# A change to a kernel

A Trainium2 kernel in raw Bass. Each change is traced through the code before it is run; then its result is given, and at the end why.

## The inputs

From the reference program:

~~~python
D_MODEL = 1024
BATCH = 1
SEQ = 256
DEPTH = 1
MLA_HEADS = 8
QK_NOPE_DIM = 64
QK_ROPE_DIM = 32
QK_HEAD_DIM = QK_NOPE_DIM + QK_ROPE_DIM
V_HEAD_DIM = 64
Q_LORA_RANK = 256
KV_LORA_RANK = 128
ROPE_THETA = 10000.0
Q_BLOCK = 128
MLA_OUT = MLA_HEADS * V_HEAD_DIM
MLA_IN = Q_LORA_RANK + KV_LORA_RANK + QK_ROPE_DIM
RWKV_HEADS = 8
RWKV_HEAD_DIM = 64
RWKV_DIM = RWKV_HEADS * RWKV_HEAD_DIM
DECAY_LORA = 64
ICLR_LORA = 64
VRES_LORA = 32
GATE_LORA = 128
RWKV_GN_EPS = 64e-5
RWKV_IN = 3 * RWKV_DIM + DECAY_LORA + ICLR_LORA + GATE_LORA
N_IN = MLA_IN + RWKV_IN
MIX_DIM = MLA_OUT + RWKV_DIM
N_EXPERTS = 32
TOP_K = 4
D_FF_EXPERT = D_MODEL
SWIGLU_LIMIT = 7.0
SWIGLU_ALPHA = 1.702
EXPERT_BLOCK = 128
DEEPNORM_ALPHA = (2 * DEPTH) ** 0.25
DEEPNORM_BETA = (8 * DEPTH) ** -0.25
LN_EPS = 1e-5
RMS_EPS = 1e-6
DEPTH_2 = 2
D_MIX = D_MODEL
HEAD_DIM = 64
FOX_WIDTH = D_MIX // 4
DIL_WIDTH = D_MIX // 4
HGRN_WIDTH = D_MIX // 2
FOX_HEADS = FOX_WIDTH // HEAD_DIM
HGRN_EXPAND = 128
def setup_inputs(seed=0):
    out = dict(first_inputs(seed))
    for name, value in second_inputs(seed + 1).items():
        if name != "x":
            out[name + "_2"] = value
    return out
def setup_inputs(seed=0):
    import zlib
    import numpy as np
    out = dict(_drawn_inputs(seed))
    spreads = {}
    factors = {'q_norm_g': 3.226,
     'kv_norm_g': 3.079,
     'mla_out_g': 2.913,
     'rwkv_w2': 4.918,
     'rwkv_a2': 3.145,
     'rwkv_k_k': 5.948,
     'rwkv_k_a': 5.257,
     'rwkv_gn_g': 4.098,
     'rwkv_gn_b': 4.517,
     'router_b': 3.451,
     'exp_b1': 7.83,
     'exp_b2': 5.177,
     'ffn1_norm_2': 4.718,
     'mix_norm_2': 4.033,
     'hgrn_lower_bounds_2': 32.443,
     'hgrn_out_norm_2': 24.764,
     'ffn2_norm_2': 5.658,
     'final_norm_2': 8.212}
    for name, (base, spread) in spreads.items():
        noise = np.random.default_rng([zlib.crc32(name.encode()), seed]).standard_normal(out[name].shape)
        drawn = base * np.exp(spread * noise) if base else spread * noise
        out[name] = jnp.asarray(drawn.astype(out[name].dtype))
    for name, factor in factors.items():
        out[name] = (out[name] * factor).astype(out[name].dtype)
    return out
~~~

## The kernel

This version passes the check below. Parts that the changes do not touch are left out, as marked.

~~~python
from contextlib import ExitStack
import numpy as np
import concourse.bass as bass
from concourse import mybir
ALU = mybir.AluOpType
ACT = mybir.ActivationFunctionType
F32 = mybir.dt.float32
F32R = mybir.dt.float32r
I32 = mybir.dt.int32
U8 = mybir.dt.uint8
AX_X = mybir.AxisListType.X
P = 128
T = 256
TT = T // P
# ... lines 15 to 18 left out
NOPE, ROPE, VDIM = 64, 32, 64
# ... lines 20 to 22 left out
HP = RW // P
RWT = 14
CH = 64
NCH = T // CH
# ... lines 27 to 30 left out
SLOTS = 64
# ... lines 32 to 51 left out
SCRATCH = 8
# ... lines 53 to 66 left out
def shape_constants():
    i = np.arange(P)
    f = np.float32
    base, rwkv = {}, {}
# ... lines 71 to 93 left out
    base["slot"] = np.tile(np.arange(SLOTS), (P, 1))
    base["rev"] = np.tile(E - np.arange(E), (P, 1))
    inv = (np.float32(10000.0) ** (-np.arange(0, ROPE, 2, dtype=f) / f(ROPE))).astype(f)
    col = np.zeros((P, 1))
# ... lines 98 to 100 left out
    inv = (np.float32(500000.0) ** (-np.arange(0, 16, 2, dtype=f) / f(16))).astype(f)
    col = np.zeros((P, 1))
    for h in range(0, P, 64):
        col[h:h + 8, 0] = inv
        col[h + 8:h + 16, 0] = inv
    base["freq_dil"] = col
    base["half_of"] = (i[:, None] // 32 % 2 == i[None] // 64)
# ... lines 108 to 130 stand in the diff
ROWS_A = [("emb_ln_g", 8), ("emb_ln_b", 8), ("ada_b", 48), ("q_norm_g", 2), ("kv_norm_g", 1), ("mla_out_g", 4),
          ("rwkv_mu", 14), ("rwkv_w0", 4), ("rwkv_a0", 4), ("rwkv_k_k", 4), ("rwkv_k_a", 4), ("rwkv_r_k", 4),
          ("rwkv_gn_g", 4), ("rwkv_gn_b", 4), ("ln1_g", 8)]
ROWS_B = [("ln1_b", 8), ("c", 8), ("ln2_g", 8), ("ln2_b", 8), ("ffn1_norm_2", 16), ("mix_norm_2", 16),
          ("hgrn_lower_bounds_2", 8), ("hgrn_out_norm_2", 8), ("ffn2_norm_2", 16), ("final_norm_2", 8)]
def row_places(rows, base):
    at, out = base, {}
# ... lines 138 to 147 left out
        self.engine, self.sem, self.own, self.count = engine, sem, own, {}
    def tell(self, ins, name):
        self.count[name] = self.count.get(name, 0) + 1
        ins.then_inc(self.sem(name), 1)
    def step(self, ins, name=None):
        name = name or self.own
        self.tell(ins, name)
        self.engine.wait_ge(self.sem(name), self.count[name])
# ... lines 156 to 161 left out
        self.block = self.nc.Block()
        self.block.__enter__()
        return self
    def sem(self, name):
        return self.pool[self.names.setdefault(name, len(self.names))]
# ... lines 167 to 173 left out
def build(nc, A, out, stop=None):
    with ExitStack() as ctx:
        names = {}
        def sb(name, shape, dt=F32, where=ctx, align=32):
            names[name] = names.get(name, 0) + 1
            if names[name] > 1:
                name = f"{name}_{names[name]}"
            return where.enter_context(nc.sbuf_tensor(name, shape, dt, align_bytes=align))
        xT = sb("xT", [P, DC, T])
        hT = sb("hT", [P, DC, T])
        base = sb("base", [P, BASE_N])
# ... lines 185 to 188 left out
        bank = [ctx.enter_context(nc.psum_tensor(f"bank{i}", [P, 512], F32)) for i in range(8)]
        loaded = [ctx.enter_context(nc.semaphore(f"slot_loaded{i}")) for i in range(RING)]
        pool = [ctx.enter_context(nc.semaphore(f"stage{i}")) for i in range(Stage.POOL)]
        loaded2 = [ctx.enter_context(nc.semaphore(f"slot_loaded_2_{i}")) for i in range(RING2)]
        used2 = ctx.enter_context(nc.semaphore("ring_units_used_2"))
        high2 = ctx.enter_context(nc.semaphore("high_parts_made_2"))
        low2 = ctx.enter_context(nc.semaphore("low_parts_made_2"))
        used = ctx.enter_context(nc.semaphore("ring_units_used"))
        used_down = ctx.enter_context(nc.semaphore("down_units_used"))
        loaded_odd = [ctx.enter_context(nc.semaphore(f"odd_slot_loaded{i}")) for i in range(8)]
# ... lines 199 to 201 left out
        ident, ones, heads64 = const("ident"), const("ones"), const("heads64")
        def par(name, c=0, n=1):
            return params[:, AT[name] + c:AT[name] + c + n]
        def slot3(k, c):
            return ring[:, k, :].rearrange("p (c n) -> p c n", c=c)
        def load_unit(sp, kind, n, src, c=None):
# ... lines 208 to 249 left out
        tab = sb("tab", [P, 4, T], where=mla)
        w_uk = sb("w_uk", [P, HEADS * NOPE], where=mla)
        w_uv = sb("w_uv", [P, HEADS * VDIM], where=mla)
# ... lines 253 to 258 stand in the diff
            return ((high[0], rest[0]), (high[1], rest[0]), (high[0], rest[1]))
        def rope_turns(dve, st, pos, freq, ang, turns):
            st.step(nc.vector.tensor_scalar(ang, pos, freq, None, ALU.mult))
            st.step(nc.vector.tensor_scalar(turns, ang, 1.0 / TWO_PI, ROUND, ALU.mult, ALU.add))
            st.step(nc.vector.tensor_scalar(turns, turns, ROUND, None, ALU.subtract))
        def rope_bounds(dve, st, ang, turns, cos, sin):
            for part in (PI_1, PI_2, PI_3):
# ... lines 266 to 271 left out
        with ExitStack() as c1, Stage(nc, pool) as S:
            x_in = ps[:, 0:2 * D // T, :].rearrange("p (a c) t -> p a (c t)", a=TT)
            rows = sb("param_rows", [P, 2, P], where=c1)
# ... lines 275 to 296 left out
            def tile_high(act, n):
# ... lines 298 to 305 left out
                nc.scalar.activation(w_parts[0][:, n % 3, :, :], tile_weights(n), ACT.Copy).then_inc(sem("high_ready"), 1)
            def tile_low(dve, n):
                dve.wait_ge(sem("high_ready"), n + 1)
                nc.vector.tensor_tensor(w_parts[1][:, n % 3, :, :], tile_weights(n), w_parts[0][:, n % 3, :, :].bitcast(F32),
                                        ALU.subtract).then_inc(sem("low_ready"), 1)
            @S.block.sync
            def _(sp):
                sp.dma_start(rows[:, :, :], A["param_rows"].rearrange("(a p) d -> p a d", p=P)).then_inc(sem("rows_loaded"), 16)
                sp.dma_start(base[:, 0:FIRST], A["const_base"][:, 0:FIRST]).then_inc(sem("base_loaded"), 16)
                for a in range(TT):
                    sp.dma_start(x_in[:, a, :], A["x"][0][P * a:P * a + P, :]).then_inc(sem(f"x_loaded{a}"), 16)
                for n in range(ADA_THIRD):
                    load_ada(sp, 0, n)
                for n in range(IN_UNITS):
                    at = 0 if n == 0 else 416 + 256 * (n - 1)
                    load_unit(sp, "in", n, cols8(A["w_in"][0], at), DC)
                    if n == 0:
                        sp.dma_start(base[:, FIRST:BASE_N], A["const_base"][:, FIRST:BASE_N]).then_inc(sem("tables_loaded"), 16)
                        sp.dma_start(posi[turn_rows, :], A["positions"].to_broadcast([P - NOPE, T])).then_inc(sem("tables_loaded"), 16)
                    if n == 2:
                        for c in range(2):
                            sp.dma_start(w_uq[:, c, :, 0:QK], A["w_uq"][0][P * c:P * c + P, :].rearrange("p (h n) -> p h n", n=QK)).then_inc(small, 16)
                        sp.dma_start(w_uk[:, :], A["w_uk"][0]).then_inc(small, 16)
                        sp.dma_start(w_uv[:, :], A["w_uv"][0]).then_inc(small, 16)
# ... lines 330 to 332 left out
            def _(act):
                st = Steps(act, sem, "act_step")
                act.dma_start(w_kv[:, :, :], cols8(A["w_in"][0], QLORA, KVLORA + NOPE)).then_inc(sem("kv_loaded"), 16)
# ... lines 336 to 349 left out
                for n in range(N_TILES):
# ... lines 351 to 375 left out
                    elif n == 11:
                        act.wait_ge(sem("k_rotated"), 1)
                        act.wait_ge(sem("low_ready"), 6)
# ... lines 379 to 454 left out
            def _(pe):
                pe.wait_ge(sem("base_loaded"), 16)
                pe.wait_ge(sem("rows_loaded"), 16)
                nc.tensor.transpose(bank[1][:, 0:N_B], rows[0:N_B, 1, :], ident[0:N_B, 0:N_B]).then_inc(sem("params_turned"), 1)
                nc.tensor.transpose(bank[0][:, 0:N_A], rows[0:N_A, 0, :], ident[0:N_A, 0:N_A]).then_inc(sem("params_turned"), 1)
# ... lines 460 to 473 left out
                    pe.wait_ge(sem("low_ready"), n + 1)
# ... lines 475 to 493 left out
        KEYS = (P, T)
        AT_KEYS = (0, P)
        def attention(n, scale):
# ... lines 497 to 530 left out
            def vector(dve, st, S, mask, dst, after_softening):
# ... lines 532 to 542 left out
                def divide(h):
# ... lines 544 to 546 left out
                    for a in range(TT):
                        part = S.probs[:, b, AT_KEYS[a]:AT_KEYS[a] + KEYS[a]]
# ... lines 549 to 564 left out
            def scalar(act, st, S, after_two):
                sem = S.sem
                def exps(h):
# ... lines 568 to 571 left out
                    for a in range(TT):
                        at = slice(AT_KEYS[a], AT_KEYS[a] + KEYS[a])
                        st.tell(nc.scalar.activation(S.probs[:, b, at], S.masked[:, b, at], ACT.Exp, bias=S.shift[:, b, a:a + 1],
                                                     scale=scale, accum_out=S.den[:, b, a:a + 1]), "probs_ready")
# ... lines 576 to 593 left out
        with ExitStack() as c3, Stage(nc, pool) as S:
# ... lines 595 to 607 left out
            def _(sp):
                sp.dma_start(lora[0:64, :], A["rwkv_w2"][0]).then_inc(recurrence_in, 16)
                sp.dma_start(lora[64:128, :], A["rwkv_a2"][0]).then_inc(recurrence_in, 16)
                sp.dma_start(g2[:, :], A["rwkv_g2"][0]).then_inc(recurrence_in, 16)
# ... lines 612 to 707 left out
        rwkv = block1.enter_context(ExitStack())
        rc = sb("rwkv_const", [P, RWKV_N], where=rwkv)
        alpha_rho = sb("alpha_rho", [P, HP, 2, T], where=rwkv)
        beta = sb("beta", [P, HP, T], where=rwkv)
        gate = sb("gate", [P, HP, T], where=rwkv)
        bonus = sb("bonus", [P, HP, T], where=rwkv)
# ... lines 714 to 719 stand in the diff
        ring_scratch = [ring[:, SCRATCH + j // 2, 1024 * (j % 2):1024 * (j % 2) + 1024] for j in range(8)]
        def rconst(name):
            at, n = RWKV_AT[name]
            return rc[:, at:at + n]
        def flat(ap):
            return ap.rearrange("p a t -> p (a t)")
        with ExitStack() as c4, Stage(nc, pool) as S:
            sem = S.sem
            sig, csum, iclr, e2, e0, e1, kk, sq = ring_scratch
            r, k, v = ps[:, 0:4, :], ps[:, 4:8, :], ps[:, 8:12, :]
            three = lambda ap: ap.rearrange("p (a t) -> p a t", t=T)
# ... lines 731 to 736 stand in the diff
            @S.block.tensor
            def _(pe):
                pe.wait_ge(recurrence_in, 48)
# ... lines 740 to 834 left out
        if stop == "rwkv_prep":
            return
        NS = HP * 2 * TT
# ... lines 838 to 846 stand in the diff
            ta_t = sb("ta_t", [P, HP, T], where=c5)
# ... lines 848 to 855 stand in the diff
                return slice(P * hp + 64 * h2, P * hp + 64 * h2 + 64)
            def tokens(a, ph):
# ... lines 858 to 863 stand in the diff
            @S.block.sync
            def _(sp):
                sp.wait_ge(sem("ta_ready"), 1)
                load_unit(sp, "wo", 0, wo_rows(1), 2)
                for n in range(0, 8, 2):
# ... lines 869 to 884 stand in the diff
                    for hp in (2 * hq, 2 * hq + 1):
                        for a in range(TT):
                            at = 2 * P * (hp % 2) + P * a
                            for h2 in range(2):
                                for ph in range(2):
# ... lines 890 to 908 stand in the diff
                    for a in range(TT):
                        at = CH * (2 * hp + a)
                        for h2 in range(2):
                            for ph in range(2):
# ... lines 913 to 939 stand in the diff
                        s_ = system(h2, hp, a)
                        for ph in range(2):
                            r = half_rows(ph)
# ... lines 943 to 950 stand in the diff
                        at = P * (s_ % 4)
                        for ph in range(2):
                            r = half_rows(ph)
                            nc.tensor.matmul(bank[s_ // 4][r, at:at + 64], inv_t[r, s_, :], nat[r, 0, a, head_cols(h2, hp)], start=True, stop=True)
                        for ph in range(2):
                            r = half_rows(ph)
                            ins = nc.tensor.matmul(bank[s_ // 4][r, at + 64:at + P], inv_t[r, s_, :], a2v[r, s_, :], start=True, stop=True)
# ... lines 958 to 1005 left out
                pe.wait_ge(sem("states_ready"), 2 * (NCH - 1))
# ... lines 1007 to 1026 left out
                for hp in range(HP):
                    for a in range(TT):
# ... lines 1029 to 1034 left out
                        for h2 in range(2):
                            for ph in range(2):
                                r = half_rows(ph)
                                ins = nc.tensor.matmul(bank[6 + ph][half_rows(h2), at:at + CH], nat[r, 3, a, head_cols(h2, hp)],
                                                       a4[r, system(h2, hp, a), :], start=False, stop=True, skip_group_check=True)
                ins.then_inc(sem("o_ready"), 1)
# ... lines 1041 to 1060 stand in the diff
                act.wait_ge(sem("ta_ready"), 1)
                for ph in range(2):
                    st.tell(nc.scalar.activation(chunks(ta_t[:, :, :], ph), bank[4 + ph][:, :].rearrange("p (s t) -> p s t", t=CH), ACT.Copy), "ta_taken")
                act.wait_ge(sem("cleared"), 1)
                act.wait_ge(sem("m_ready"), 1)
                for ph in range(2):
                    for h2 in range(2):
                        rows = half_rows(h2)
# ... lines 1069 to 1072 left out
                for c in range(1, NCH):
                    act.wait_ge(sem("state_ready"), c)
                    for h2 in range(2):
                        rows = half_rows(h2)
                        st.tell(nc.scalar.activation(states[rows, c, :, rows], state[rows, c % 2, :, :], ACT.Copy), "states_ready")
                act.wait_ge(used, UNIT[("ada2", ADA_THIRD - 1)] + 1)
                st.tell(nc.scalar.activation(mod_rows[:, :], bank[2][:, :], ACT.Copy), "mod_rows_ready")
                act.wait_ge(sem("o_ready"), 1)
                nc.scalar.activation(chunks(hT[:, 4:8, :], 0), bank[6][:, :].rearrange("p (s t) -> p s t", t=CH), ACT.Copy)
            @S.block.vector
# ... lines 1083 to 1127 stand in the diff
                dve.wait_ge(sem("n_ready"), 1)
                for c in range(NCH - 1):
                    if c:
                        dve.wait_ge(sem("m_state"), c)
# ... lines 1132 to 1148 left out
        with ExitStack() as c6, Stage(nc, pool) as S:
# ... lines 1150 to 1155 left out
            def _(sp):
                for n in (1, 2):
                    load_unit(sp, "wo", n, wo_rows(n + 1), 2)
# ... lines 1159 to 1184 left out
            def _(act):
                for j in range(2):
                    act.wait_ge(sem("centered"), j + 1)
                    nc.scalar.activation(square_pairs[j], pairs[j], ACT.Square).then_inc(sem("squares"), 1)
                for j in range(2):
                    act.wait_ge(sem("vars"), j + 1)
                    nc.scalar.activation(square_pairs[j], bank[6 + j][:, :], ACT.Sqrt, bias=64e-5, scale=1.0 / 64).then_inc(sem("roots"), 1)
            @S.block.vector
            def _(dve):
                st = Steps(dve, sem, "dve_step")
                for j in range(2):
                    dve.wait_ge(sem("means"), j + 1)
                    st.tell(nc.vector.scalar_tensor_tensor(pairs[j], bank[4 + j][:, :], -1.0 / 64, pairs[j], ALU.mult, ALU.add), "centered")
                for j in range(2):
                    dve.wait_ge(sem("squares"), j + 1)
                    st.step(nc.vector.tensor_tensor(pairs[j], pairs[j], flat(gate[:, 2 * j:2 * j + 2, :]), ALU.mult))
                for j in range(2):
                    dve.wait_ge(sem("roots"), j + 1)
                    st.step(nc.vector.reciprocal(square_pairs[j], square_pairs[j]))
                    st.step(nc.vector.tensor_tensor(pairs[j], pairs[j], square_pairs[j], ALU.mult))
                    nc.vector.tensor_tensor(pairs[j], pairs[j], flat(bonus[:, 2 * j:2 * j + 2, :]), ALU.add)
# ... lines 1206 to 1209 left out
        def layer_norm(S, x, root, sq, banks, total=None):
            sem = S.sem
            mean, var = bank[banks[0]][:, 0:T], bank[banks[1]][:, 0:T]
            def tensor(pe):
# ... lines 1214 to 1216 left out
                else:
                    for c in range(DC):
                        pe.wait_ge(sem("x_ready"), c + 1)
# ... lines 1220 to 1226 left out
            def scalar(act):
# ... lines 1228 to 1231 left out
                nc.scalar.activation(root, var, ACT.Sqrt, bias=1e-5, scale=1.0 / D).then_inc(sem("root_ready"), 1)
# ... lines 1233 to 1250 left out
        with ExitStack() as c7, Stage(nc, pool) as S:
# ... lines 1252 to 1274 left out
            def _(sp):
                sp.wait_ge(sem("b_loaded"), 128)
                for k in range(0, 8, 2):
                    sp.dma_start(ring_odd[:, k:k + 2, :], up_rows(1, k)).then_inc(loaded_odd[k], 16)
                for n in (2, 3, 0, 1):
                    if 8 + n in WO_SLOTS:
                        sp.wait_ge(used, UNIT[("wo", WO_SLOTS.index(8 + n))] + 1)
                    sp.dma_start(slot3(8 + n, 2), A["exp_w2"][0, 0, T * n:T * n + T, :].rearrange("(p x) n -> p x n", x=2)
                                 ).then_inc(loaded[8 + n], 16)
# ... lines 1284 to 1327 left out
            def _(act):
                act.dma_start(w_r[:, :, :], A["router_w"][0].rearrange("(c p) e -> p c e", p=P)).then_inc(sem("router_loaded"), 16)
                act.dma_start(b_r[:, :], A["router_b"].to_broadcast([P, E])).then_inc(sem("router_loaded"), 16)
# ... lines 1331 to 1694 left out
        levels = prods[:, 0:NLEV * P]
        rope2 = sb("rope2", [P, 2, T])
        lower = sb("lower", [P, 2, 4])
# ... lines 1698 to 1843 left out
        def opening(S, f):
# ... lines 1845 to 1856 left out
            def scalar(act):
# ... lines 1858 to 1863 left out
                for c in range(DC):
                    act.wait_ge(sem("scaled"), c // 2 + 1)
                    nc.scalar.activation(h_parts[0][:, c, :], xT[:, c, :], ACT.Identity, bias=open_gain[:, 1, c:c + 1],
                                         scale=open_gain[:, 0, c:c + 1]).then_inc(sem(f + "h_high"), 1)
# ... lines 1868 to 1907 left out
        def ffn(S, f, L, base_unit, norm_name, first, flip, update, after, tables=None, opens=None):
# ... lines 1909 to 1983 left out
            def _(act):
                def activate(r, g):
                    act.wait_ge(sem(f + "gate_scaled"), r * BODY + (g + 1))
                    nc.scalar.activation(silu[:, g % 2, :], silu[:, g % 2, :], ACT.Silu).then_inc(sem(f + "silu"), 1)
                def during(r, n):
                    mat, g = kind[n - 1]
                    if n >= 2 and mat == "gate":
                        activate(r, g)
                    if base_unit + n + AHEAD < U_ALL:
                        split_high(act, base_unit + n + AHEAD, r)
                    if n == 2:
                        take_root(act)
                        activate(r, 0)
                if opens:
                    opens[1](act)
                else:
                    parts_high(act)
                for n in range(LOOP_AT):
                    during(0, n)
                with act.Fori(0, REPS) as r:
                    for n in range(LOOP_AT, LOOP_AT + LOOP2):
                        during(r, n)
                for n in range(LOOP_AT + REPS * LOOP2, FFN_UNITS):
                    during(0, n)
                    if tables and n == FFN_UNITS - 1:
                        tables[0](act)
            @S.block.vector
            def _(dve):
                def scale_gate(r, g):
                    dve.wait_ge(used2, used_up_to(r, "gate", g))
                    nc.vector.tensor_tensor(pair(silu[:, g % 2, :]), pair(bank_of("gate", g)[:, :]), two_roots, ALU.mult
                                            ).then_inc(sem(f + "gate_scaled"), 1)
# ... lines 2016 to 2018 left out
                def make_units(r, g):
# ... lines 2020 to 2023 left out
                    u, high, low = silu[:, g % 2, :], u_parts[0][:, g % 2, :], u_parts[1][:, g % 2, :]
# ... lines 2025 to 2070 left out
        def mixing(S, f, L, base_unit, flip, update):
# ... lines 2072 to 2084 left out
            def _(gps):
                gps.wait_ge(sem(f + "total"), 1)
                nc.gpsimd.memset(at_[:, :, :, :], 0.0).then_inc(sem(f + "cleared"), 1)
            @S.block.tensor
            def _(pe):
# ... lines 2090 to 2126 left out
                def scores(h):
# ... lines 2128 to 2135 left out
                    rows = slice(64 * (h % 2), 64 * (h % 2) + 64)
# ... lines 2137 to 2268 left out
            def _(act):
# ... lines 2270 to 2291 left out
                def exps(h):
# ... lines 2293 to 2296 left out
                    for a in range(TT):
                        at = slice(AT_KEYS[a], AT_KEYS[a] + KEYS[a])
                        st.tell(nc.scalar.activation(probs[:, b, at], masked[:, b, at], ACT.Exp, bias=shift[:, b, a:a + 1],
                                                     scale=0.125, accum_out=den[:, b, a:a + 1]), f + "probs")
# ... lines 2301 to 2357 left out
            def _(dve):
# ... lines 2359 to 2407 left out
                def scale(h):
# ... lines 2409 to 2411 left out
                    for a in range(TT):
                        part = probs[:, b, AT_KEYS[a]:AT_KEYS[a] + KEYS[a]]
# ... lines 2414 to 2418 left out
                def level(n):
# ... lines 2420 to 2424 left out
                    else:
# ... lines 2426 to 2429 left out
                        blocks = 4 * T // (2 * b)
# ... lines 2431 to 2436 left out
                    for j in range(2):
                        blocks = at_[:, 2 * j:2 * j + 2, :, :].rearrange("p h b t -> p (h b) t")
# ... lines 2439 to 2521 left out
        def tables(S):
# ... lines 2523 to 2528 left out
            def vector(dve, part):
                st = Steps(dve, sem, f"table_step{part}")
# ... lines 2531 to 2558 left out
        for L in range(LAYERS):
            with Stage(nc, pool) as S:
# ... lines 2561 to 2563 left out
                def _(sp):
                    if L == 0:
                        for u in range(RING2):
                            load2(sp, u)
                        sp.dma_start(posi2[:, :], A["positions_2"].to_broadcast([P, T])).then_inc(small, 16)
                        sp.dma_start(levels, A["const_levels"]).then_inc(small, 16)
                        sp.wait_ge(S.sem("bias_cleared"), 1)
                        for row in (0, 32):
                            sp.dma_start(fox_bias[row:row + 4, :], A["fox_forget_bias_2"].rearrange("l h -> h l"), allow_slow_non_contiguous=True
                                         ).then_inc(small, 16)
                    sp.dma_start(w_ff[:, :, :], A["w_in_2"][L, :, 768:772].rearrange("(c p) n -> p c n", p=P)).then_inc(S.sem("m_ff_loaded"), 16)
                    for u in range(at + RING2, min(at + LAYER_UNITS + RING2, U_ALL)):
                        load2(sp, u)
# ... lines 2577 to 2581 left out
        with ExitStack() as ce, Stage(nc, pool) as S:
# ... lines 2583 to 2587 left out
            def _(pe):
                for c in range(DC):
                    if c % 4 == 0:
                        pe.wait_ge(sem("squares"), c // 4 + 1)
                    ins = nc.tensor.matmul(bank[0][:, 0:T], ones, sq[:, c, :], start=(c == 0), stop=(c == DC - 1))
                ins.then_inc(sem("total_ready"), 1)
                for n in range(4):
                    for j in range(4):
                        c = 4 * (n // 2) + j
                        pe.wait_ge(sem("h_ready"), c + 1)
                        ins = nc.tensor.transpose(bank[1 + n][:, P * j:P * j + P], hT[:, c, P * (n % 2):P * (n % 2) + P], ident)
                    ins.then_inc(sem("y_turned"), 1)
            @S.block.scalar
            def _(act):
                for j in range(2):
                    nc.scalar.activation(sq[:, 4 * j:4 * j + 4, :], xT[:, 4 * j:4 * j + 4, :], ACT.Square).then_inc(sem("squares"), 1)
                act.wait_ge(sem("total_ready"), 1)
                nc.scalar.activation(root[:, :], bank[0][:, 0:T], ACT.Sqrt, bias=1e-6, scale=1.0 / D).then_inc(sem("root_ready"), 1)
                for n in range(4):
                    act.wait_ge(sem("y_turned"), n + 1)
                    nc.scalar.activation(y[:, n % 2, 512 * (n // 2):512 * (n // 2) + 512], bank[1 + n][:, :], ACT.Copy).then_inc(sem("y_ready"), 1)
            @S.block.vector
            def _(dve):
                st = Steps(dve, sem, "dve_step")
                dve.wait_ge(sem("root_ready"), 1)
                st.step(nc.vector.reciprocal(root[:, :], root[:, :]))
                for c in range(DC):
                    st.tell(nc.vector.scalar_tensor_tensor(hT[:, c, :], xT[:, c, :], par("final_norm_2", c), root[:, :], ALU.mult, ALU.mult), "h_ready")
            @S.block.sync
            def _(sp):
                for n in range(4):
                    sp.wait_ge(sem("y_ready"), n + 1)
                    cols = slice(512 * (n // 2), 512 * (n // 2) + 512)
                    sp.dma_start(out_rows[:, n % 2, cols], y[:, n % 2, cols]).then_inc(sem("stored"), 16)
                sp.wait_ge(sem("stored"), 64)
INPUTS = ["x", "c", "positions", "emb_ln_g", "emb_ln_b", "ada_w", "ada_b", "w_in", "q_norm_g", "w_uq", "kv_norm_g",
# ... lines 2624 to 2628 left out
def param_rows(inputs):
    rows = np.zeros((2 * P, P), np.float32)
# ... lines 2631 to 2635 left out
    return np.concatenate([np.asarray(a, np.float32) for a in parts.values()], 1)
def kernel(**inputs):
# ... lines 2638 to 2640 left out
    packed = {name for name, _ in ROWS_A + ROWS_B}
    arrays = {name: np.ascontiguousarray(inputs[name]) for name in INPUTS if name not in packed}
    arrays["param_rows"] = param_rows(inputs)
# ... lines 2644 to 2649 stand in the diff
    build(nc, A, out)
    r = run(nc, [{f"in_{n}_dram": a for n, a in arrays.items()}], core_ids=[0])
    return r.results[0]["out_0_dram"]
~~~

## The check

Each version is built for the chip and then run in the instruction-level simulator with its race detector on. The run must end, and the outputs must be finite and agree with the reference within bounds. A version can fail by a data race, a semaphore race, a deadlock, NaN or inf, wrong values, a read of memory that it has not written, or a refusal by the build. The simulator fills memory that was never written with NaN and refuses most reads of bytes that still belong to an earlier tile.

## Change 1, to the kernel above

~~~diff
--- before.py
+++ after.py
@@ -108,23 +108,21 @@
     base["expert_of"] = (i[:, None] % 32 == np.arange(E)[None])
     row, col = i[:, None] % CH, np.arange(CH)[None]
     rwkv["above2"] = np.concatenate([row < col, row <= col], 1)
-    rwkv["below"] = row > col
     rwkv["same"] = row == col
-    for b in (1, 2, 4, 8, 16, 32):
-        rwkv[f"lower{b}"] = (row // (2 * b) == col // (2 * b)) & (row % (2 * b) >= b) & (col % (2 * b) < b)
-    rwkv["lower1_t"] = (row // 2 == col // 2) & (col % 2 >= 1) & (row % 2 < 1)
+    later = [(row // (2 * b) == col // (2 * b)) & (row % (2 * b) >= b) & (col % (2 * b) < b) for b in (1, 2, 4, 8, 16, 32)]
+    earlier = [(row // (2 * b) == col // (2 * b)) & (row % (2 * b) < b) & (col % (2 * b) >= b) for b in (1, 2, 4, 8, 16, 32)]
     rwkv["no_start"] = np.tile((np.arange(HP * T) % CH != 0), (P, 1))
     levels = [i[:, None] == i[None]]
     for b in (1, 2, 4, 8, 16, 32, 64):
         levels.append((i[:, None] // (2 * b) == i[None] // (2 * b)) & (i[None] % (2 * b) >= b) & (i[:, None] % (2 * b) < b))
-    return base, rwkv, np.concatenate(levels, 1).astype(np.float32)
+    return base, rwkv, np.concatenate(levels, 1).astype(np.float32), np.stack(later + earlier, 1).astype(np.uint8)
 def columns(parts):
     at, where = 0, {}
     for name, a in parts.items():
         where[name] = (at, a.shape[1])
         at += a.shape[1]
     return where, at
-BASE_PARTS, RWKV_PARTS, LEVEL_MASKS = shape_constants()
+BASE_PARTS, RWKV_PARTS, LEVEL_MASKS, BLOCK_MASKS = shape_constants()
 BASE_AT, BASE_N = columns(BASE_PARTS)
 RWKV_AT, RWKV_N = columns(RWKV_PARTS)
 NLEV = 8
@@ -253,6 +251,7 @@
         own_rows, partner_rows, turn_rows = slice(NOPE, QK), slice(QK, P), slice(NOPE, P)
         SMALL_MLA = 16 * 4
         small = ctx.enter_context(nc.semaphore("small_weights_loaded"))
+        blocks_loaded = ctx.enter_context(nc.semaphore("block_masks_loaded"))
         recurrence_in = ctx.enter_context(nc.semaphore("recurrence_weights_loaded"))
         wo_first_loaded = ctx.enter_context(nc.semaphore("first_output_rows_loaded"))
         def parts_of(high, rest):
@@ -714,6 +713,7 @@
         nat = sb("nat", [P, 4, TT, RW], where=rwkv)
         chunk_decay = sb("chunk_decay", [P, HP, NCH], where=rwkv)
         wo_first = sb("wo_first", [P, 2, D], where=rwkv)
+        block_masks = sb("block_masks", [P, 12, CH], U8, where=rwkv)
         def wo_rows(n):
             return A["w_o"][0][T * n:T * n + T, :].rearrange("(c p) n -> p c n", p=P)
         kappa = ps[:, 4:8, :]
@@ -731,6 +731,7 @@
             @S.block.sync
             def _(sp):
                 sp.dma_start(rc[:, :], A["const_rwkv"]).then_inc(sem("const_loaded"), 16)
+                sp.dma_start(block_masks[:, :, :], A["const_blocks"]).then_inc(blocks_loaded, 16)
                 sp.dma_start(wo_first[:, :, :], wo_rows(0)).then_inc(wo_first_loaded, 16)
                 for n in range(ADA_THIRD):
                     load_ada(sp, 2, n)
@@ -838,9 +839,8 @@
         with ExitStack() as c5, Stage(nc, pool) as S:
             sem = S.sem
             lt_a3, a2_a4 = (ring[:, SCRATCH + j, :].rearrange("p (s x t) -> p s x t", s=NS, x=2) for j in range(2))
-            lt, a3, a2, a4 = lt_a3[:, :, 0, :], lt_a3[:, :, 1, :], a2_a4[:, :, 0, :], a2_a4[:, :, 1, :]
-            low, inv, inv_t, low_b = (x.rearrange("p (s t) -> p s t", t=CH) for x in ring_scratch[4:8])
-            xs = lt
+            a3, a2, a4 = lt_a3[:, :, 1, :], a2_a4[:, :, 0, :], a2_a4[:, :, 1, :]
+            low, inv, inv_t, xs = (x.rearrange("p (s t) -> p s t", t=CH) for x in ring_scratch[4:8])
             za = ring[:, SCRATCH + 2, :].rearrange("p (s x) -> p s x", s=NS)
             a2v = w_kv_flat[:, RW:3 * RW].rearrange("p (s i) -> p s i", s=NS)
             us = w_kv_flat[:, 0:2 * RW].rearrange("p (a x y i) -> p a x y i", a=TT, x=HP, y=2)
@@ -848,8 +848,8 @@
             step_m = sb("step_m", [P, NCH, HP, P], where=c5)
             state = sb("state", [P, 2, HP, 64], where=c5)
             states = sb("states", [P, NCH, HP, P], where=c5)
-            LEVELS = (2, 4, 8, 16, 32)
-            KAPPA_LEVEL = 1
+            LEVELS = 5
+            KAPPA_LEVELS = (0, 1)
             def system(h2, hp, a):
                 return 8 * h2 + 2 * hp + a
             def head_cols(h2, hp):
@@ -858,6 +858,10 @@
                 return slice(P * a + CH * ph, P * a + CH * ph + CH)
             def half_rows(ph):
                 return slice(64 * ph, 64 * ph + 64)
+            def inverse_rows(s_, ph):
+                return half_rows(ph if s_ % 2 else 1 - ph)
+            def group(x, g):
+                return x[:, g:NS:2, :]
             def chunks(ap, ph):
                 return ap.rearrange("p h (a x t) -> p (h a) x t", a=TT, x=2)[:, :, ph, :]
             SYSTEMS = [(h2, hp, a) for h2 in range(2) for hp in range(HP) for a in range(TT)]
@@ -869,16 +873,6 @@
                     k = (n + 4) % 8
                     sp.wait_ge(used, UNIT[("ada2", n + 1)] + 1)
                     sp.dma_start(ring[:, k:k + 2, :], up_rows(0, k)).then_inc(loaded[k], 16)
-            @S.block.gpsimd
-            def _(gps):
-                gps.wait_ge(sem("low_ready"), 2)
-                for n, b in enumerate(LEVELS):
-                    for q in range(2):
-                        if n:
-                            gps.wait_ge(sem("x_ready"), 2 * (n - 1) + q + 1)
-                        nc.gpsimd.tensor_tensor(low_b[:, 8 * q:8 * q + 8, :], low[:, 8 * q:8 * q + 8, :],
-                                                rconst(f"lower{b}").unsqueeze(1).to_broadcast([P, 8, CH]), ALU.mult
-                                                ).then_inc(sem("low_b_ready"), 1)
             @S.block.tensor
             def _(pe):
                 def products(src, hq, bank_of):
@@ -890,19 +884,36 @@
                                     ins = nc.tensor.matmul(bank[bank_of(h2)][half_rows(ph), at:at + P], src[half_rows(h2), hp, tokens(a, ph)],
                                                            alpha_rho[half_rows(h2), hp, :, tokens(a, ph)], start=True, stop=True)
                     ins.then_inc(sem("products"), 1)
-                def grow(n, q):
-                    for s_ in range(8 * q, 8 * q + 8):
+                def place(b, rows, s_):
+                    return bank[b][rows, CH * (s_ // 2):CH * (s_ // 2) + CH]
+                def x_product(s_, ph):
+                    return nc.tensor.matmul(place(s_ % 2, inverse_rows(s_, ph), s_), low[half_rows(ph), s_, :], inv_t[half_rows(ph), s_, :],
+                                            start=True, stop=True)
+                def growth_t(s_, ph):
+                    r = inverse_rows(s_, ph)
+                    return nc.tensor.matmul(place(2 + s_ % 2, half_rows(ph), s_), inv[r, s_, :], xs[r, s_, :], start=True, stop=True)
+                def wait_x(n, g):
+                    if n:
+                        pe.wait_ge(sem(f"grown_t{g}"), n)
+                    else:
+                        pe.wait_ge(sem("inv_t_set"), 4)
+                        pe.wait_ge(sem("low_ready"), 2)
+                        pe.wait_ge(sem("products_taken"), 2)
+                def wait_growth_t(n, g):
+                    pe.wait_ge(sem(f"x_taken{g}"), n + 1)
+                    if n:
+                        pe.wait_ge(sem(f"grown{g}"), n)
+                    else:
+                        pe.wait_ge(sem("inv_set"), 2)
+                        pe.wait_ge(sem("products_taken"), 4)
+                def growth(n, g):
+                    if n == LEVELS - 1:
+                        return
+                    for s_ in range(g, NS, 2):
                         for ph in range(2):
-                            r = half_rows(ph)
-                            ins = nc.tensor.matmul(bank[2 + q][r, CH * (s_ % 8):CH * (s_ % 8) + CH], inv[r, s_, :], xs[r, s_, :], start=True, stop=True)
-                    ins.then_inc(sem("growth_t"), 1)
-                    if n == len(LEVELS) - 1:
-                        return
-                    for s_ in range(8 * q, 8 * q + 8):
-                        for ph in range(2):
-                            r = half_rows(ph)
-                            ins = nc.tensor.matmul(bank[4 + q][r, CH * (s_ % 8):CH * (s_ % 8) + CH], xs[r, s_, :], inv[r, s_, :], start=True, stop=True)
-                    ins.then_inc(sem("growth"), 1)
+                            r = inverse_rows(s_, ph)
+                            ins = nc.tensor.matmul(place(4 + g, r, s_), xs[r, s_, :], inv[r, s_, :], start=True, stop=True)
+                    ins.then_inc(sem(f"growth{g}"), 1)
                 for hq in range(2):
                     products(beta, hq, lambda h2: 2 * hq + h2)
                 for hp in range(HP):
@@ -913,27 +924,47 @@
                                 ins = nc.tensor.matmul(bank[4 + h2][half_rows(ph), at:at + CH], alpha_rho[half_rows(h2), hp, 0, tokens(a, ph)],
                                                        beta[half_rows(h2), hp, tokens(a, ph)], start=True, stop=True)
                 ins.then_inc(sem("low_product"), 1)
-                products(kappa, 0, lambda h2: 6 + h2)
-                for n, b in enumerate(LEVELS):
-                    for q in range(2):
-                        pe.wait_ge(sem("low_b_ready"), 2 * n + q + 1)
-                        pe.wait_ge(sem("inv_ready"), 2 * n + q + 1)
-                        if n == 0 and q == 0:
-                            pe.wait_ge(sem("products_taken"), 4)
-                            pe.wait_ge(sem("low_ready"), 2)
-                        for s_ in range(8 * q, 8 * q + 8):
+                for hp in range(HP):
+                    for a in range(TT):
+                        at = CH * (2 * hp + a)
+                        for h2 in range(2):
                             for ph in range(2):
-                                r = half_rows(ph)
-                                ins = nc.tensor.matmul(bank[q][r, CH * (s_ % 8):CH * (s_ % 8) + CH], low_b[r, s_, :], inv_t[r, s_, :],
-                                                       start=True, stop=True)
-                        ins.then_inc(sem("x_ready"), 1)
-                    for q in range(2):
-                        pe.wait_ge(sem("x_taken"), 2 * n + q + 1)
-                        pe.wait_ge(sem("inv_grown"), 2 * n + q + 1)
-                        grow(n, q)
-                    if n == KAPPA_LEVEL:
-                        pe.wait_ge(sem("products_taken"), 6)
-                        products(kappa, 1, lambda h2: 6 + h2)
+                                ins = nc.tensor.matmul(bank[6 + h2][inverse_rows(system(h2, hp, a), ph), at:at + CH],
+                                                       alpha_rho[half_rows(h2), hp, 0, tokens(a, ph)],
+                                                       beta[half_rows(h2), hp, tokens(a, ph)], start=True, stop=True)
+                ins.then_inc(sem("low_turned"), 1)
+                wait_x(0, 0)
+                for s_ in range(0, NS, 2):
+                    for ph in range(2):
+                        ins = x_product(s_, ph)
+                ins.then_inc(sem("x_ready0"), 1)
+                for n in range(LEVELS):
+                    wait_x(n, 1)
+                    wait_growth_t(n, 0)
+                    for s_ in range(0, NS, 2):
+                        for ph in range(2):
+                            grown = growth_t(s_, ph)
+                        for ph in range(2):
+                            ins = x_product(s_ + 1, ph)
+                    grown.then_inc(sem("growth_t0"), 1)
+                    ins.then_inc(sem("x_ready1"), 1)
+                    growth(n, 0)
+                    if n in KAPPA_LEVELS:
+                        pe.wait_ge(sem("products_taken"), 4 + 2 * n)
+                        products(kappa, n, lambda h2: 6 + h2)
+                    wait_growth_t(n, 1)
+                    if n + 1 < LEVELS:
+                        wait_x(n + 1, 0)
+                    for s_ in range(0, NS, 2):
+                        for ph in range(2):
+                            grown = growth_t(s_ + 1, ph)
+                        if n + 1 < LEVELS:
+                            for ph in range(2):
+                                ins = x_product(s_, ph)
+                    grown.then_inc(sem("growth_t1"), 1)
+                    if n + 1 < LEVELS:
+                        ins.then_inc(sem("x_ready0"), 1)
+                    growth(n, 1)
                 pe.wait_ge(sem("products_taken"), 8)
                 for q in range(2):
                     for h2, hp, a in SYSTEMS[8 * q:8 * q + 8]:
@@ -943,8 +974,9 @@
                             ins = nc.tensor.matmul(bank[6 + q][r, 64 * (s_ % 8):64 * (s_ % 8) + 64], a2[r, s_, :], nat[r, 3, a, head_cols(h2, hp)],
                                                    start=True, stop=True)
                     ins.then_inc(sem("a2v_ready"), 1)
+                for g in range(2):
+                    pe.wait_ge(sem(f"grown_t{g}"), LEVELS)
                 for q in range(2):
-                    pe.wait_ge(sem("inv_ready"), 2 * len(LEVELS) + q + 1)
                     pe.wait_ge(sem("a2v_taken"), q + 1)
                     for h2, hp, a in SYSTEMS[8 * q:8 * q + 8]:
                         s_ = system(h2, hp, a)
@@ -1041,20 +1073,24 @@
             @S.block.scalar
             def _(act):
                 st = Steps(act, sem, "act_step")
+                def clear(k):
+                    h2, c = k % 2, 1 + k // 2 % 3
+                    rows, other = half_rows(h2), half_rows(1 - h2)
+                    nc.scalar.activation((step_m, states)[k // 6][rows, c, :, other], ident[rows, None, 0:64].to_broadcast([64, HP, 64]), ACT.Copy, scale=0.0)
+                for x in (inv_t, inv):
+                    st.tell(nc.scalar.activation(x, rconst("same").unsqueeze(1).to_broadcast([P, NS, CH]), ACT.Copy), "identities")
+                act.wait_ge(sem("low_product"), 1)
                 for h2 in range(2):
-                    rows, other = half_rows(h2), half_rows(1 - h2)
-                    for blocks in (step_m, states):
-                        for c in range(1, NCH):
-                            nc.scalar.activation(blocks[rows, c, :, other], ident[rows, None, 0:64].to_broadcast([64, HP, 64]), ACT.Copy, scale=0.0)
+                    st.tell(nc.scalar.activation(flat(low[:, 8 * h2:8 * h2 + 8, :]), bank[4 + h2][:, :], ACT.Copy), "low_ready")
+                for n in range(LEVELS):
+                    for g in range(2):
+                        act.wait_ge(sem(f"x_ready{g}"), n + 1)
+                        st.tell(nc.scalar.activation(group(xs, g), bank[g][:, :].rearrange("p (s t) -> p s t", t=CH), ACT.Copy), f"x_taken{g}")
+                        if n:
+                            clear(2 * (n - 1) + g)
+                for k in range(2 * (LEVELS - 1), 12):
+                    clear(k)
                 nc.scalar.activation(states[:, 0, :, :], ident[:, None, :].to_broadcast([P, HP, P]), ACT.Copy, scale=0.0).then_inc(sem("cleared"), 1)
-                for n in range(len(LEVELS)):
-                    for q in range(2):
-                        act.wait_ge(sem("x_ready"), 2 * n + q + 1)
-                        if n:
-                            act.wait_ge(sem("growth"), 2 * (n - 1) + q + 1)
-                        else:
-                            act.wait_ge(sem("inv_ready"), q + 1)
-                        st.tell(nc.scalar.activation(xs[:, 8 * q:8 * q + 8, :], bank[q][:, :].rearrange("p (s t) -> p s t", t=CH), ACT.Copy), "x_taken")
                 for q in range(2):
                     act.wait_ge(sem("a2v_ready"), q + 1)
                     st.tell(nc.scalar.activation(flat(a2v[:, 8 * q:8 * q + 8, :]), bank[6 + q][:, :], ACT.Copy), "a2v_taken")
@@ -1083,45 +1119,57 @@
             def _(dve):
                 st = Steps(dve, sem, "dve_step")
                 above2 = rconst("above2").unsqueeze(1).to_broadcast([P, 4, P])
-                eight = lambda name: rconst(name).unsqueeze(1).to_broadcast([P, 8, CH])
                 def mask(dst, k, hq, b):
                     dve.wait_ge(sem("products"), k)
                     for h2 in range(2):
                         s_ = system(h2, 2 * hq, 0)
                         st.tell(nc.vector.tensor_tensor(dst[:, s_:s_ + 4, :, :].rearrange("p s x t -> p s (x t)"),
                                                         bank[b + h2][:, :].rearrange("p (s x) -> p s x", s=4), above2, ALU.mult), "products_taken")
+                def block_mask(n, systems):
+                    return block_masks[:, n:n + 1, :].to_broadcast([P, systems, CH])
+                dve.wait_ge(blocks_loaded, 16)
+                dve.wait_ge(sem("identities"), 1)
                 for hq in range(2):
-                    mask(lt_a3, hq + 1, hq, 2 * hq)
-                dve.wait_ge(sem("low_product"), 1)
-                for q in range(2):
-                    st.step(nc.vector.tensor_tensor(low[:, 8 * q:8 * q + 8, :], bank[4 + q][:, :].rearrange("p (s t) -> p s t", t=CH),
-                                                    eight("below"), ALU.mult), "low_ready")
-                for q in range(2):
-                    part = slice(8 * q, 8 * q + 8)
-                    st.step(nc.vector.tensor_tensor(inv_t[:, part, :], lt[:, part, :], eight("lower1_t"), ALU.mult))
-                    st.step(nc.vector.tensor_tensor(inv_t[:, part, :], inv_t[:, part, :], eight("same"), ALU.add), "inv_ready")
-                for q in range(2):
-                    part = slice(8 * q, 8 * q + 8)
-                    st.step(nc.vector.tensor_tensor(inv[:, part, :], low[:, part, :], eight("lower1"), ALU.mult))
-                    st.step(nc.vector.tensor_tensor(inv[:, part, :], inv[:, part, :], eight("same"), ALU.add), "inv_grown")
-                mask(a2_a4, 3, 0, 6)
-                for n, b in enumerate(LEVELS):
-                    for q in range(2):
-                        part = slice(8 * q, 8 * q + 8)
-                        dve.wait_ge(sem("growth_t"), 2 * n + q + 1)
-                        st.step(nc.vector.tensor_tensor(flat(inv_t[:, part, :]), bank[2 + q][:, :], flat(inv_t[:, part, :]), ALU.add), "inv_ready")
-                        if b != LEVELS[-1]:
-                            dve.wait_ge(sem("growth"), 2 * n + q + 1)
-                            st.step(nc.vector.tensor_tensor(flat(inv[:, part, :]), bank[4 + q][:, :], flat(inv[:, part, :]), ALU.add), "inv_grown")
-                    if n == KAPPA_LEVEL:
-                        mask(a2_a4, 4, 1, 6)
-                    if n == KAPPA_LEVEL + 1:
-                        for m in range(HP):
+                    dve.wait_ge(sem("products"), hq + 1)
+                    for h2 in range(2):
+                        s_ = system(h2, 2 * hq, 0)
+                        st.tell(nc.vector.copy_predicated(inv_t[:, s_:s_ + 4, :], block_mask(6, 4),
+                                                          bank[2 * hq + h2][:, :].rearrange("p (s x t) -> p s x t", s=4, x=2)[:, :, 0, :]), "inv_t_set")
+                for hq in range(2):
+                    for h2 in range(2):
+                        s_ = system(h2, 2 * hq, 0)
+                        st.tell(nc.vector.tensor_tensor(a3[:, s_:s_ + 4, :], bank[2 * hq + h2][:, :].rearrange("p (s x t) -> p s x t", s=4, x=2)[:, :, 1, :],
+                                                        rconst("above2")[:, CH:2 * CH].unsqueeze(1).to_broadcast([P, 4, CH]), ALU.mult), "products_taken")
+                    if hq == 0:
+                        dve.wait_ge(sem("low_turned"), 1)
+                        dve.wait_ge(sem("identities"), 2)
+                        for h2 in range(2):
+                            st.tell(nc.vector.copy_predicated(inv[:, 8 * h2:8 * h2 + 8, :], block_mask(0, 8),
+                                                              bank[6 + h2][:, :].rearrange("p (s t) -> p s t", t=CH)), "inv_set")
+                dve.wait_ge(sem("inv_t_set"), 4)
+                dve.wait_ge(sem("inv_set"), 2)
+                for n in range(LEVELS):
+                    for g in range(2):
+                        dve.wait_ge(sem(f"growth_t{g}"), n + 1)
+                        if n:
+                            dve.wait_ge(sem(f"grown_t{g}"), n)
+                        st.tell(nc.vector.copy_predicated(group(inv_t, g), block_mask(6 + n + 1, 8), bank[2 + g][:, :].rearrange("p (s t) -> p s t", t=CH)),
+                                f"grown_t{g}")
+                        if n + 1 < LEVELS:
+                            dve.wait_ge(sem(f"growth{g}"), n + 1)
+                            if n:
+                                dve.wait_ge(sem(f"grown{g}"), n)
+                            st.tell(nc.vector.copy_predicated(group(inv, g), block_mask(n + 1, 8), bank[4 + g][:, :].rearrange("p (s t) -> p s t", t=CH)),
+                                    f"grown{g}")
+                    if n in KAPPA_LEVELS:
+                        mask(a2_a4, 3 + n, n, 6)
+                    if n in (2, 3):
+                        for m in (2 * n - 4, 2 * n - 3):
                             ins = nc.vector.scalar_tensor_tensor(bonus[:, m, :], bonus[:, m, :], par("rwkv_gn_b", m), gate[:, m, :], ALU.add, ALU.mult)
-                        st.step(ins)
-                    if n == KAPPA_LEVEL + 2:
-                        for m in range(HP):
-                            nc.vector.tensor_scalar(gate[:, m, :], gate[:, m, :], par("rwkv_gn_g", m), None, ALU.mult)
+                        st.tell(ins, "bonus_gated")
+                dve.wait_ge(sem("bonus_gated"), 2)
+                for m in range(HP):
+                    nc.vector.tensor_scalar(gate[:, m, :], gate[:, m, :], par("rwkv_gn_g", m), None, ALU.mult)
                 for k in range(4):
                     dve.wait_ge(sem("za_ready"), k + 1)
                     st.tell(nc.vector.tensor_copy(flat(za[:, 4 * k:4 * k + 4, :]), bank[k][:, :]), "za_taken")
@@ -2644,6 +2692,7 @@
     arrays["const_base"] = side_by_side(BASE_PARTS)
     arrays["const_rwkv"] = side_by_side(RWKV_PARTS)
     arrays["const_levels"] = LEVEL_MASKS
+    arrays["const_blocks"] = BLOCK_MASKS
     A = {n: nc.dram_tensor(f"in_{n}_dram", a.shape, mybir.dt.from_np(a.dtype), kind="ExternalInput").ap()
          for n, a in arrays.items()}
     out = nc.dram_tensor("out_0_dram", (1, T, D), F32, kind="ExternalOutput").ap()
~~~

### Trace

1. Hunks in order.
 - Constants: `below`, `lower*` and `lower1_t` leave `rwkv`; a uint8 stack of 12 masks `[128,12,64]` appears (0-5 `later`, 6-11 `earlier`).
 - New semaphore `blocks_loaded`; new tile `block_masks` U8, 768 B per partition, loaded in c4 on sync.
 - c5 aliases: `lt` and `low_b` go; `low, inv, inv_t, xs` take `ring_scratch[4:8]`.
 - gpsimd block removed. PE: levels interleaved by system parity g; banks 0/1 x, 2/3 growth_t, 4/5 growth, 6/7 turned low and kappa.
 - ACT: identities, low copies, xs copies, deferred clears. DVE: `copy_predicated` into `inv_t` and `inv`. Host: `const_blocks`.

2. Masks. `i[:, None] % CH` gives row `[128,1]`, col `[1,64]`; each mask is `[128,64]`, and `np.stack(..., 1)` over 12 gives `[128,12,64]` uint8, matching the tile. The four-value return feeds the four-name unpack. Do old users of `rconst("lower..")` remain? The printed c5 uses are all deleted; `same`, `above2` and `no_start` stay.

3. Layout of `inverse_rows`. Odd s_: rows ph. Even s_: rows 1-ph. `system` is 8*h2+2*hp+a, so parity is a. `low` and `inv_t` sit at rows ph; `inv` and `xs` of even systems sit at swapped halves. `x_product`: lhsT `low[half_rows(ph)]`, rhs `inv_t[half_rows(ph)]`, same K rows; output at `inverse_rows`. `growth_t`: lhsT `inv[r]`, rhs `xs[r]`, output at `half_rows(ph)`, where `inv_t` lives. `growth`: lhsT `xs[r]`, rhs `inv[r]`, output at r, where `inv` lives. Consistent. Turned low: written to `inverse_rows(system)` in bank 6+h2, columns CH*(2hp+a), and copied to `inv[:, 8*h2:8*h2+8]`, index 2hp+a. Consistent.

4. Mathematics. Products write lhsT=beta (rows are beta tokens), columns alpha tokens; `above2` keeps row<col, so `inv_t` takes upper entries, mask 6 = `earlier` b=1: row%2<1, col%2>=1. This equals the old `lower1_t`. Low has rows alpha, columns beta: mask 0 `later` b=1. Old `inv` was same+low*lower1. Same.
 At level n, b=2^(n+1). x = low.T @ inv_t with unmasked `low`; previously low_b masked. `low` now holds the whole product including upper and diagonal entries. Does the mask on the result suffice? X = L^T·Vt, where Vt is block diagonal with blocks of size b. growth_t = inv.T @ X = (inv^T) L^T Vt, inv block diagonal also. The (p,q) block depends only on L^T's (p,q) block, so picking the strictly upper off-diagonal block under `earlier` b gives exactly Vt_p·L^T_pq·Vt_q. The sign convention is the old one, since old code added the same expression. In that target region old `inv_t` was zero, so copying equals adding. growth = X.T @ inv = Vt^T L inv, masked with `later[n+1]`. Correct; garbage elsewhere is finite and masked out.
 Mask indices: `block_mask(6+n+1)` reaches 11 at n=4; `block_mask(n+1)` reaches 4. b=32 is index 5 or 11. Right.

5. Could inverse_rows break the masks by partition? Masks depend on row%64, equal in both halves. Closed.

6. Operands of `copy_predicated`: mask U8 SBUF broadcast, data F32 PSUM, output F32 SBUF. One PSUM input. Start partitions are 0 for all, so the quadrant rule that the Trainium skill gives for CopyPredicated's inputs is met. The mask `block_masks[:, n:n+1, :].to_broadcast([P, systems, CH])` expands a size-1 dim. Does the mask dtype match? `U8` is defined already, so integer masks seem in prior use; the Trainium skill does not say more. Dtype of `inv_t`: the ring's dtype is in left-out lines; matmul on them is as before.
 Shapes: out `[P,4,64]`, data `[P,4,64]` via `[:, :, 0, :]`; group: `x[:, g:NS:2, :]` is 8 systems, and bank view `(s t)` is 8×64. Systems g,g+2,... map to `CH*(s_//2)`, order 0..7. Right.

7. Scratch overlap. `ring_scratch[j]` is ring slot 8+j//2, so 4..7 lie in slots 10 and 11. `lt_a3` and `a2_a4` take slots 8 and 9; `za` takes slot 10, i.e. `low` and `inv`. When is `za` written? After `za_ready`, produced after the PE's inv_t matmuls, following `grown_t{g}>=5`. Readers of `low` (x products) and `inv` (growth_t at n=4) are PE instructions before; `za_ready` is incremented by a later matmul, and PE matmuls complete in program order. DVE's own last write to `inv` (`grown1`=4) was awaited at n=4 by `wait_growth_t`. Closed. Old code had the same slots for low and inv.

8. ACT's first writes, `inv_t` and `inv` from `same`. Was c4 done with scratch 4..7 (e0,e1,kk,sq)? A Stage boundary separates the blocks. Is `rc` loaded? c4 waited `const_loaded` on its own; the Block's exit orders the engines. The pre-change gpsimd reads of `rconst` came after its wait for `low_ready`; the pre-change DVE read it unguarded by any c5 wait. `block_masks` has `blocks_loaded` waited at 16 on DVE. It is one DMA of 16. Does the alpha_rho/beta data feed PE without wait? Unchanged.
 U8 const `[128,768]` DMA into a `[P,12,64]` tile: source `const_blocks` has the 3-D shape. `arrays[...]` sets it and `mybir.dt.from_np` maps uint8. The comma form of A includes it since the dict is built after.

9. PE run, banks. `products(beta,0)`→banks 0,1; hq=1→banks 2,3. low_product→4,5; turned→6,7. Then `wait_x(0,0)`: `inv_t_set`>=4, `low_ready`>=2, `products_taken`>=2. Bank 0 x output overwrites products of hq=0: readers are `inv_t` copies (all four, inv_t_set 4) and a3 masks for hq=0 (products_taken 2). ACT `low_ready` 2 frees nothing but banks 4,5. Growth_t n=0 writes banks 2,3: needs products_taken 4. Growth writes bank 4: `low_ready` 2 was awaited. Kappa n=0 writes 6,7: `products_taken`>=4 and `inv_set`>=2, awaited in `wait_growth_t(0,0)`. Closed.

10. Level trips, PE: loop n=0: `wait_x(0,1)`; `wait_growth_t(0,0)`: x_taken0>=1. growth_t to bank 2, x_product(odd) to bank 1. growth(0,0) to bank 4. Then kappa 0. `wait_growth_t(0,1)`: x_taken1>=1. `wait_x(1,0)`: grown_t0>=1. DVE for g=0: waits growth_t0>=1, tells grown_t0; waits growth0>=1. PE emits growth_t0 before waiting grown_t0. x_product(even,n=1) writes bank 0: was it read? x_taken0>=1 was awaited. growth_t(odd) bank 3.
 n=1: `wait_x(1,1)`: grown_t1>=1, x bank 1 (x_taken1>=1 known). `wait_growth_t(1,0)`: x_taken0>=2, grown0>=1. growth_t bank 2: previous reader is DVE grown_t0>=1, waited in wait_x. growth bank 4: reader grown0>=1, waited. Bank 5: grown1>=1 in wait_growth_t(1,1). growth_t bank 3: grown_t1 awaited. Kappa at n=1: `products_taken`>=6, from DVE's mask after n=0. DVE n=0 processes g=0 then g=1 then mask: g=1 needs growth_t1 1 and growth1 1, emitted by PE in n=0 after. PE's wait at n=1 is after these. No cycle. Last: `products_taken`>=8 after n=1's mask: reached.

11. xs overwrite: ACT writes group g of xs at n upon x_ready{g}>=n+1. Did PE finish reading xs group g (growth_t and growth of n-1)? x_ready0 for n=1 is incremented on an x product issued after growth_t(0,0) and growth(0,0) reading xs g=0; MATMULs complete in order. x_ready1 for n=1 comes after growth(0,1). Closed. inv_t overwrite by DVE at grown_t0 level n: readers are x_product(g=0,n), before growth_t0. The increment is on `grown`, the last growth_t; later x products in that interleave read the other group. Closed. `inv` group overwrite after growth{g}: growth_t and growth reads both precede. At n=0, ACT's write of xs versus PE: first use.

12. Interleaved writes to bank quadrants: x_product g=1 writes bank 1 after x_taken1. For n=0, wait_x(0,1) covers bank 1. PE row tiles: a matmul into one bank from different row tiles at once gives an error only in the same bank × quadrant. For x_product, system even: row tile ph writes columns 1-ph; distinct ph go to distinct halves of the bank. All in bank g share parity, so each half has one row tile. growth_t g=0: row r=1-ph, output ph; same. Turned low: row tile is h2, bank 6+h2, one row tile per bank. The parity split closes this.

13. Zero/`start=True`: each is a single matmul, no accumulation, so cleared bits do no harm.

14. `low_ready` copies: ACT reads banks 4,5 after `low_product`. Shape `flat(low[:, 8h2:...])` `[P,512]`. DVE meanwhile reads banks 0-3, then 6,7; PE writes 6,7. No clash. DVE waits `low_turned` before 6,7.

15. Waits on DVE against own writes. `inv_t_set` 4 and `inv_set` 2 are awaited before the level loop; for n>0 grown waits on n. `bonus_gated`: `bonus` and `gate` columns; n=2 m=0,1; n=3 m=2,3; told on the last of each pair. Does waiting 2 before scaling `gate` cover the earlier one in the pair? In-order completion on the strict FIFO; the prior code told on the last of four likewise. `identities` 1 is inv_t, 2 is inv: two tells in order, each waited from the same FIFO engine.
 x_taken uses `tell`; a semaphore with one engine each. `grown_t` waited by DVE and PE, monotone.

16. Clears. `clear(k)`: k 0..11, h2=k%2, c=1+(k//2)%3, block k//6. Covers both h2, c 1..3, both tiles. In the loop, n=1..4, g: k=0..7; the remainder 8..11. `cleared` is told afterwards on `states[:,0]`; the wait that follows is `act.wait_ge(sem("cleared"), 1)`. Who else writes these? PE's use and the step_m fill come after it. Does any DVE write to `step_m`/`states` precede? Left-out lines; ACT's later writes go to [rows, rows]. `ta_taken` follows a2v; unaffected.
 ta_t ACT copies read banks 4+ph after `ta_ready`: bank 4,5 last DVE reader is grown1 n=3, and PE's wait at n=4 on grown{g}>=4 covers it. a2v writes banks 6,7 after products_taken 8. Bank 0..3 for za: bank 2,3 reader grown_t 5 awaited; bank 0,1: x_taken{g}=5 awaited in wait_growth_t(4,g). 

17. Removed `pe.wait inv_ready` at the end is replaced by `grown_t`>=5. Any left-out user of `x_ready`, `inv_ready` or `lt`? Not visible in print. The use of a3 is unaffected. Stage.POOL's semaphore count is in left-out lines; new names: inv_t_set, identities, low_turned, inv_set, x_ready0/1, x_taken0/1, grown0/1, grown_t0/1, growth0/1, growth_t0/1, bonus_gated, less about nine removed (`low_b_ready`, `x_ready`, `inv_ready`, `inv_grown`, `growth_t`, `growth`, `x_taken`, `dve_step`...). Net growth is about eight; that limit is unseen. Space: +768 B, while `rc` loses 8×64×4 = 2048 B, so a net saving.

18. Uninitialised data: does masked-out garbage include NaN? All 512 columns of each bank and both halves are written: 8 systems × 64 columns × two ph. No gap. The finite unmasked products of kappa-type magnitude go through X; entries stay finite unless huge. Alpha/beta scaled by exponentials of decay could be large in the upper part of `low`, but the raw product was already computed and multiplied by a 0 mask, finite.

19. Forecast: no fault follows. The riskiest access is the interleaved write of bank 0 by next-level x products, closed by `pe.wait_ge(sem(f"x_taken{g}"), n + 1)`; the second is `copy_predicated` in place of add, closed by the block-diagonal argument. Remaining doubt lies in the unseen semaphore pool size and the growth of unmasked magnitudes. The version is expected to pass.

Verdict before the run: it passes the check (chance of passing: 77 in 100).

### Result

The version passed the check. It also gave the right result on a Trainium2 chip.

## Why change 1 passed

A near version failed with a semaphore race:

~~~text
SemaphoreRace: SP (I-1430) increments semaphore 226:recurrence_weights_loaded from 48 to 64 and is not ordered after PE (I-1451)'s wait for it >= 48, which can be met by SP (I-1022) (incremented it to 16), SP (I-1023) (incremented it to 32), SP (I-1024) (incremented it to 48) and also by SP (I-1023) (incremented it to 32), SP (I-1024) (incremented it to 48) and this update: on hardware the wait may pass after either.
~~~

From that version to this one:

~~~diff
--- before.py
+++ after.py
@@ -252,4 +252,5 @@
         SMALL_MLA = 16 * 4
         small = ctx.enter_context(nc.semaphore("small_weights_loaded"))
+        blocks_loaded = ctx.enter_context(nc.semaphore("block_masks_loaded"))
         recurrence_in = ctx.enter_context(nc.semaphore("recurrence_weights_loaded"))
         wo_first_loaded = ctx.enter_context(nc.semaphore("first_output_rows_loaded"))
@@ -731,5 +732,5 @@
             def _(sp):
                 sp.dma_start(rc[:, :], A["const_rwkv"]).then_inc(sem("const_loaded"), 16)
-                sp.dma_start(block_masks[:, :, :], A["const_blocks"]).then_inc(recurrence_in, 16)
+                sp.dma_start(block_masks[:, :, :], A["const_blocks"]).then_inc(blocks_loaded, 16)
                 sp.dma_start(wo_first[:, :, :], wo_rows(0)).then_inc(wo_first_loaded, 16)
                 for n in range(ADA_THIRD):
@@ -1077,5 +1078,4 @@
                     rows, other = half_rows(h2), half_rows(1 - h2)
                     nc.scalar.activation((step_m, states)[k // 6][rows, c, :, other], ident[rows, None, 0:64].to_broadcast([64, HP, 64]), ACT.Copy, scale=0.0)
-                act.wait_ge(recurrence_in, 64)
                 for x in (inv_t, inv):
                     st.tell(nc.scalar.activation(x, rconst("same").unsqueeze(1).to_broadcast([P, NS, CH]), ACT.Copy), "identities")
@@ -1128,5 +1128,5 @@
                 def block_mask(n, systems):
                     return block_masks[:, n:n + 1, :].to_broadcast([P, systems, CH])
-                dve.wait_ge(recurrence_in, 64)
+                dve.wait_ge(blocks_loaded, 16)
                 dve.wait_ge(sem("identities"), 1)
                 for hq in range(2):
~~~

The easiest place to break was the load of the new masks. The three DMAs into `lora` and `g2` each add 16 to `recurrence_in`, and PE proceeds at `pe.wait_ge(recurrence_in, 48)`. The near version let the `block_masks` DMA add a fourth 16 to that semaphore.

The message names SP (I-1430) raising it from 48 to 64, not ordered after PE (I-1451)'s wait for 48. That wait could be met by I-1022, I-1023 and I-1024, or by I-1023, I-1024 and the new DMA. I-1022 is likely the `rwkv_w2` load, so PE could proceed without those rows.

The rule is in the message. The Trainium skill's DMA page supports it: completion is not FIFO per issuing engine, and DMAs sharing a semaphore can fill each other's count.

Here `.then_inc(blocks_loaded, 16)` is the only increment of its semaphore in the printed lines, and `dve.wait_ge(blocks_loaded, 16)` needs all of it. `recurrence_in` returns to three increments and a wait for 48, so only all three meet it. ACT's identities read `rconst("same")` from `rc`, not `block_masks`, so dropping ACT's wait for 64 uncovers no printed mask read. A stale weight read on the chip was not run.

The trace in hindsight. The forecast was right. Step 8 decided it: `blocks_loaded` is waited at 16 and fed by one DMA of 16. It did not ask what sharing `recurrence_in` would have done.

Step 17 is false at "less about nine removed" and "Net growth is about eight". The diff drops seven printed names, eight if `dve_step` has no left-out user, against seventeen new ones, so the net is ten or nine.

Step 17's pool limit and step 8's `const_loaded` wait rested on left-out lines; step 6's mask dtype and step 18's magnitudes were partly guesses. The pass settles, for these inputs, that the pool sufficed, the build took the U8 mask and the values stayed within bounds. The chip result agrees for its run.

To carry over. When a change adds a DMA, check whether its semaphore already has a wait at a lower count that the new increment could help meet before an earlier load lands. A semaphore of its own, waited at the full 16, keeps both waits unambiguous.
